# A change to a kernel

A Trainium2 kernel in raw Bass. Each change is traced through the code before it is run; then its result is given, and at the end why.

## The inputs

From the reference program:

~~~python
D_MODEL = 2048
BATCH = 1
SEQ = 256
DEPTH = 1
GRID_W = 64
CTX_LEN = 256
N_MIXERS = 3
N_MOD = 6
MLP_HIDDEN = 4 * D_MODEL
NORM_EPS = 1e-6
FNET_GROUPS = 8
FNET_GROUP_DIM = D_MODEL // FNET_GROUPS
HGRN_EXPAND = 128
HGRN_HEADS = D_MODEL // HGRN_EXPAND
HGRN_DK = HGRN_EXPAND
HGRN_DV = D_MODEL // HGRN_HEADS
HGRN_F = HGRN_HEADS * HGRN_DK
HGRN_CHUNK = 16
DIFF_HEAD_DIM = 128
DIFF_HEADS = D_MODEL // (2 * DIFF_HEAD_DIM)
DIFF_V_DIM = 2 * DIFF_HEAD_DIM
Q_BLOCK = 128
ROPE_BASE = 10000.0
F32 = jnp.float32
HEAD_DIM = 128
D_MIX = D_MODEL
GLA_HEADS = D_MIX // 2 // HEAD_DIM
GLA_DK = HEAD_DIM // 2
GLA_DV = HEAD_DIM
GLA_RANK = 16
GLA_TAU = 16.0
GLA_CHUNK = 64
FOX_HEADS = D_MIX // 4 // HEAD_DIM
FOX_BLOCK = 128
MEM_HEADS = 4
MEM_TOKENS = 256
N_OUT_HEADS = GLA_HEADS + FOX_HEADS + MEM_HEADS
D_FF = 4 * D_MODEL
EPS = 1e-6
_drawn_inputs = setup_inputs
def setup_inputs(seed=0):
    out = dict(first_inputs(seed))
    for name, value in second_inputs(seed + 1).items():
        if name != "x":
            out[name + "_2"] = value
    return out
def setup_inputs(seed=0):
    import zlib
    import numpy as np
    out = dict(_drawn_inputs(seed))
    spreads = {}
    factors = {'b_mod': 3.461,
     'attn_norm_g_2': 3.87,
     'fox_q_norm_g_2': 8.0,
     'fox_k_norm_g_2': 8.0,
     'mem_norm_g_2': 8.0,
     'mem_q_norm_g_2': 8.0,
     'mem_k_norm_g_2': 8.0,
     'out_norm_g_2': 6.7,
     'mlp_norm_g_2': 12.086}
    for name, (base, spread) in spreads.items():
        noise = np.random.default_rng([zlib.crc32(name.encode()), seed]).standard_normal(out[name].shape)
        drawn = base * np.exp(spread * noise) if base else spread * noise
        out[name] = __import__('jax').numpy.asarray(drawn.astype(out[name].dtype))
    for name, factor in factors.items():
        out[name] = (out[name] * factor).astype(out[name].dtype)
    return out
~~~

## The kernel

This version passes the check below. Parts that the changes do not touch are left out, as marked.

~~~python
from contextlib import ExitStack
import concourse.bass as bass
import numpy as np
from concourse import mybir
F32 = mybir.dt.float32
F32R = mybir.dt.float32r
U8 = mybir.dt.uint8
ALU = mybir.AluOpType
ACT = mybir.ActivationFunctionType
AX = mybir.AxisListType
P = 128
D = 2048
S = 256
HALVES = S // P
KT = D // P
FF = 4 * D
GC = 512
CH = 8
RAW = 8
FIRST = 12
QT = FF // D
GQ = D // GC
MODC = 1024
MODN = KT * D // MODC
QUAD = 4
QP = P // QUAD
SC1_QUADS = tuple(n for n in range(32) if n // QUAD not in (3, 7))
# ... lines 28 to 34 stand in the diff
GLA_TAU = 16.0
LEVELS = (128, 64, 32, 16, 8, 4, 2, 1, 0)
W_IN = dict(gq=0, gk=512, gv=1024, gg=2048, ga=3072, fq=3088, fk=3600, fv=4112, fg=4624, ff=5136, mq=5140, mg=5652)
VROW = dict(c=0, ng0=16, ng2=32, attn=48, mem=64, mlp=80, out=96, gab=112, fqg=116, fkg=117, mqg=118, mkg=119)
VROWS = 120
def program(nc, x, c, w_mod, b_mod, norm_g, w_mlp_in, w_mlp_out, fnet_w_out, mem, attn_g, w_in, gla_w2, gla_b,
            fox_b, fox_qg, fox_kg, mem_g, w_mem_kv, mem_qg, mem_kg, out_g, w_out, mlp_g, w_up, w_down,
            k_ident, k_dft, k_mask, k_levels, out):
    ctx = ExitStack()
    with ctx:
        sems = {}
        def sem(name):
            if name not in sems:
                sems[name] = ctx.enter_context(nc.semaphore(name))
            return sems[name]
        BASE = 16512
        KB = 1024
        O_WH, O_RAW = 0, 32 * KB
# ... lines 53 to 65 left out
        wh = at("wh", [P, CH, 2, GC], F32R, O_WH)
        wl = at("wl", [P, FIRST, 2, GC], F32R, O_RAW)
# ... lines 68 to 72 left out
        tmp = at("tmp", [P, 4, S], F32, O_TMP)
# ... lines 74 to 129 left out
        ps = ctx.enter_context(nc.psum_tensor("ps", [P, 8, 512], F32))
# ... lines 131 to 134 left out
        def rows(w):
            return w.rearrange("(kt p) n -> p kt n", p=P)
        def flat(ap):
            return ap.rearrange("p a b -> p (a b)")
# ... lines 139 to 141 left out
        C_MEM = C_SC1 + MODN
        C_G1 = C_MEM + 2 * CH + MODN
        C_FN = C_G1 + MODN
        C_SH2 = C_FN + GQ * CH + MODN
        C_ML1 = C_SH2 + MODN + HEAD
        G_MEM, G_FN, G_ML1 = 0, 2, 2 + GQ
        G_WIN = G_ML1 + 2 * QT * GQ
        G_WO = G_WIN + 12
# ... lines 150 to 162 stand in the diff
        def mod_part(n):
            return n % KT, n // KT
        def mod_c(c0, n):
# ... lines 166 to 179 stand in the diff
            if cc < C_ML1:
                return SLOT_AT[cc], USES[SLOT_AT[cc]].index(cc) + 1
            s, n = (cc - C_ML1) % RAW, (cc - C_ML1) // RAW
            return s, FIRST_USES[s] + n + 1
        def on_pe(cc):
            vec, n = MOD_TILE[cc]
            return n in PE_MOD.get(vec, ())
        def mod_used(cc):
            return sem("mod_pe" if on_pe(cc) else "mod_dve"), sum(1 for o in MOD_TILE if o <= cc and on_pe(o) == on_pe(cc))
# ... lines 189 to 199 left out
        def _(sp):
            def load(cc, view):
                s, use = slot_of(cc)
                before = USES[s][use - 2] if use > 1 else None
                if before in CHUNK_AT:
                    sp.wait_ge(sem("chunk_used"), CHUNK_AT[before] + 1)
                elif before is not None:
                    sp.wait_ge(*mod_used(before))
                sp.dma_start(raw_slot(s, view), view).then_inc(sem(f"raw_landed{s}"), 16)
            def raw_slot(s, view):
                return raw[:, s, :] if len(view.shape) == 2 else raw[:, s, :].rearrange("p (t n) -> p t n", t=2)
            def mod_view(vec, n):
                kt, half = mod_part(n)
                return w_mod[0, kt * P:(kt + 1) * P, vec * D + half * MODC:vec * D + (half + 1) * MODC]
            def weight(w, i, col):
                return rows(w)[:, 2 * i:2 * i + 2, col:col + GC]
            sp.dma_start(y[:, :, :], mem[0].rearrange("(a p) d -> p a d", p=P)).then_inc(sem("mem_in"), 16)
            row_loads(sp, 1)
            sp.dma_start(h[:, :, :], x[0].rearrange("(a p) d -> p a d", p=P)).then_inc(sem("x_in"), 16)
            for n in range(MODN):
                load(C_SC1 + n, mod_view(1, n))
            for m in range(2 * CH):
                load(chunk_c(m), weight(w_mem_kv, m % CH, (m // CH) * GC))
                for j in range(2):
                    load(chunk_c(m) + 1 + j, mod_view(0, 2 * m + j))
            for n in range(MODN):
                load(C_G1 + n, mod_view(2, n))
            for m in range(CH * G_FN, CH * G_ML1):
# ... lines 228 to 238 stand in the diff
                    sp.dma_start(raw[:, i, :].rearrange("p (t n) -> p t n", t=2),
                                 view_of(i)).then_inc(sem(f"raw_landed{i}"), 16)
            def mlp_loads(G0, w1, w2_):
                def quarter(q, first_group=0):
                    with sp.Fori(first_group, GQ) as g:
                        ring_group(q * 64 + g * 8 + CH * G0,
                                   lambda i: rows(w1)[:, 2 * i:2 * i + 2, bass.ds(q * D + g * GC, GC)])
                    with sp.Fori(0, GQ) as g:
# ... lines 247 to 256 stand in the diff
                    with sp.Fori(0, QT) as q:
                        quarter(q)
            mlp_loads(G_ML1, w_mlp_in[0], w_mlp_out[0])
            for k, (name, off) in enumerate(WIN_GROUPS):
                ring_group(CH * (G_WIN + k),
                           lambda i: rows(w_in)[:, 2 * i:2 * i + 2, W_IN[name] + off:W_IN[name] + off + GC])
            with sp.Fori(0, GQ) as g:
                ring_group(g * 8 + CH * G_WO,
                           lambda i: rows(w_out)[:, 2 * i:2 * i + 2, bass.ds(g * GC, GC)])
            mlp_loads(G_ML2, w_up, w_down)
            for g in range(GQ):
                sp.wait_ge(sem("evacuated"), G_ML2 + 2 * QT * GQ - GQ + g + 1)
                sp.dma_start(out[0].rearrange("(a p) d -> p a d", p=P)[:, :, g * GC:(g + 1) * GC],
                             h[:, :, g * GC:(g + 1) * GC]).then_inc(sem("stored"), 16)
            sp.wait_ge(sem("stored"), 16 * GQ)
        @block.gpsimd
        def _(pool):
# ... lines 274 to 289 left out
            pool.dma_start(mk_dram, flat(mkt[:, :, :])).then_inc(sem("mk_spilled"), 16)
            pool.wait_ge(sem("evacuated"), 2)
            pool.dma_start(mv_dram, flat(mvt[:, :, :])).then_inc(sem("mv_spilled"), 16)
# ... lines 293 to 299 left out
            pool.wait_ge(sem("evacuated"), G_ML1)
# ... lines 301 to 311 left out
            pool.dma_start(wsr[:, :, 0:16], rows(w_in)[:, :, W_IN["ga"]:W_IN["ga"] + 16]).then_inc(sem("narrow_in"), 16)
            pool.dma_start(wsr[:, :, 32:36], rows(w_in)[:, :, W_IN["ff"]:W_IN["ff"] + 4]).then_inc(sem("narrow_in"), 16)
            pool.dma_start(w2[:, :], gla_w2).then_inc(sem("narrow_in"), 16)
            for half in range(2):
                if half == 0:
                    pool.wait_ge(sem("slot_used"), 2 + MODN)
                else:
                    pool.wait_ge(sem("slot_used"), 3 + MODN)
                side_gain(2 + half, 3, half)
            pool.wait_ge(sem("slot_used"), 4 + MODN)
            pool.dma_start(mask[:, :, :], k_mask.rearrange("p (a s) -> p a s", a=HALVES)).then_inc(sem("att_const"), 16)
            pool.wait_ge(sem("h_piece"), 12)
            pool.dma_start(h_dram, flat(h[:, :, :])).then_inc(sem("h_spilled"), 16)
# ... lines 325 to 329 left out
            pool.dma_start(flat(mk[:, :, :]), mk_dram).then_inc(sem("mkv_in"), 16)
            pool.dma_start(flat(mv[:, :, :]), mv_dram).then_inc(sem("mkv_in"), 16)
# ... lines 332 to 334 left out
            pool.dma_start(flat(fcb[:, :, :]), fc_dram.rearrange("h s -> (h s)").rearrange("(o n) -> o n", o=1)
                           .to_broadcast([P, 4 * S])).then_inc(sem("fc_in"), 16)
            pool.dma_start(fcq[:, :].rearrange("p (h t) -> p h t", h=4),
                           fc_dram.rearrange("h (t p) -> p h t", p=P), allow_slow_non_contiguous=True).then_inc(sem("fc_in"), 16)
            pool.wait_ge(sem("mem_pv"), 1)
            pool.wait_ge(sem("h_spilled"), 16)
            pool.dma_start(flat(h[:, :, :]), h_dram).then_inc(sem("h_back"), 16)
# ... lines 342 to 361 stand in the diff
                        if beside:
                            beside(4 * t + j)
                last.then_inc(sem("chunk_used"), 1)
            def N_chunk(G, i, act, wide, s, split, bank=None, beside=None):
                pe.wait_ge(sem("w_lo"), split)
                par = G % 2
# ... lines 368 to 377 left out
                last.then_inc(sem("chunk_used"), 1)
            def bank_free(G):
                if not isinstance(G, int) or G >= 2:
                    pe.wait_ge(sem("evacuated"), G - 1)
            def transposes(build, src, rounds=range(4), drained=None):
                for half in range(HALVES):
                    pe.wait_ge(sem("dg_ready"), 2 * build + half + 1)
                for r in rounds:
                    if build == 0 and r:
                        pe.wait_ge(sem("xt_ready"), r)
                    elif r >= 2:
                        if drained is None:
                            pe.wait_ge(sem("xt_ready"), 4 * build + r - 1)
# ... lines 391 to 403 left out
            def mod_rows(vec, c0, n0, bank):
                mine = [n for n in PE_MOD[vec] if n // KT == n0 // KT]
                tiles = [(n % KT, mod_c(c0, n)) for n in range(n0, n0 + QUAD)]
                for _, cc in tiles:
                    s, r = slot_of(cc)
                    pe.wait_ge(sem(f"raw_landed{s}"), 16 * r)
                for col in range(2):
                    for j, (kt, cc) in enumerate(tiles):
                        last = mm(ps[j * QP:(j + 1) * QP, bank + col, :], silu32[:, kt, :],
                                  raw[:, slot_of(cc)[0], col * GC:(col + 1) * GC], start=n0 == mine[0],
                                  stop=n0 + QUAD - 1 == mine[-1], skip_group_check=True, tile_position=(0, j * QP))
                        if col == 1:
                            last.then_inc(mod_used(cc)[0], 1)
# ... lines 417 to 422 left out
            def mod_sum(a, bank, halves=(0, 1), kts=None, end=True):
                for kt in kts or range(8 * halves[0], 8 * halves[-1] + 8):
                    last = mm(ps[:, bank, kt:kt + 1], (acc[0], acc[1], acc2)[a][:, kt * P:(kt + 1) * P], ones[:, 0:1], start=True, stop=True,
                              skip_group_check=True)
                if end:
                    last.then_inc(sem("mod_mm"), 1)
# ... lines 429 to 456 left out
            for g in range(6):
# ... lines 458 to 460 left out
                if g == 2:
                    pe.wait_ge(sem("rows_folded"), 1)
# ... lines 463 to 468 left out
            pe.wait_ge(sem("rows_folded"), 2)
            def sh1_rows(m):
                if m % 2 == 1 and 2 * m + 1 in PE_MOD["sh1"]:
                    if m == CH + 1:
                        pe.wait_ge(sem("rows_folded"), 3)
                    mod_rows("sh1", C_MEM, 2 * m - 2, 6)
            for i in range(CH):
                if i % 2 == 0:
                    pe.wait_ge(sem("xt_ready"), 1 + i // 2)
                if i == 3:
                    pe.wait_ge(sem("const_set"), 2)
                    pe.wait_ge(sem("xt_ready"), 4)
# ... lines 481 to 486 left out
            for i in range(CH):
                if i == 0:
                    pe.wait_ge(sem("mod_out"), 1)
                if i == 5:
                    pe.wait_ge(sem("evacuated"), 1)
                    pe.wait_ge(sem("rows_folded"), 3)
# ... lines 493 to 516 left out
            pe.wait_ge(sem("rows_folded"), 4)
            pe.wait_ge(sem("mk_ln"), 1)
            dft_tokens(7, sum_pair(1, 1, range(4, 8)))
            pe.wait_ge(sem("evacuated"), 2)
# ... lines 521 to 528 left out
            pe.wait_ge(sem("rows_folded"), 6)
# ... lines 530 to 533 left out
            for n in (KT - 1, MODN - 1):
                pe.wait_ge(*mod_used(mod_c(C_G1, n)))
# ... lines 536 to 544 left out
            for n in (KT - 1, MODN - 1):
                pe.wait_ge(*mod_used(mod_c(C_FN, n)))
            mod_sum(1, 7)
            pe.wait_ge(sem("evacuated"), G_ML1 - 1)
            for n in (4, 8):
                mod_rows("sh2", C_SH2, n, 2)
            pe.wait_ge(sem("mod_out"), 3)
            transposes(1, h, drained="x1t_out")
# ... lines 553 to 567 stand in the diff
                    for i in range(CH):
                        if i % 2 == 0 and e == 0:
                            pe.wait_ge(sem("u_lo"), q * 4 + (ups + i // 2 + 1))
                        N_chunk(G0 + e, i, u, True, i, q * 64 + p * 16 + (CH * (G0 + 4 + e) + i + 1))
                def down_by_halves():
                    G = G0 + QT * 2 * GQ - 1
                    pe.wait_ge(sem("evacuated"), G - 1)
                    for half in range(HALVES):
                        for i in range(CH):
                            if half == 0:
                                pe.wait_ge(sem("w_lo"), CH * G + i + 1)
# ... lines 579 to 584 left out
                            if half == 1:
                                done.then_inc(sem("chunk_used"), 1)
# ... lines 587 to 593 left out
                def up(q, p, e, after=None):
                    pe.wait_ge(sem("evacuated"), q * 8 + p * 2 + (G0 + e - 1))
                    for i in range(CH):
                        if i % 2 == 0 and e == 0:
                            pe.wait_ge(sem("xt_ready"), 4 * build + (build == 3) + 1 + i // 2)
                        T_chunk(G0 + e, i, True, i, q * 64 + p * 16 + (CH * (G0 + e) + i + 1))
                        if after:
# ... lines 601 to 609 stand in the diff
                                up(q, p, e)
                    if last:
                        for p in range(2):
                            for e in range(2):
                                if p == 1 and e == 1:
                                    down_by_halves()
                                else:
                                    down(q, p, e)
                    else:
                        with pe.Fori(0, 2) as p:
                            for e in range(2):
                                down(q, p, e)
# ... lines 622 to 630 left out
            def g2_rows():
                pe.wait_ge(sem("slot_used"), 2 + MODN)
                gate_rows(1, (2, 3, 6, 7))
            def raw_turn(r, half):
                pe.wait_ge(sem("h_piece"), 4 + 4 * half + r + 1)
                if r == 3:
                    pe.wait_ge(sem("xt_ready"), 8 + 2)
# ... lines 638 to 644 left out
            pe.wait_ge(sem("evacuated"), G_WIN - 1)
# ... lines 646 to 653 left out
            def att_narrow():
                pe.wait_ge(sem("ws_lo"), 1)
                pe.wait_ge(sem("xt_ready"), 13)
# ... lines 657 to 721 left out
            for k, (name, off) in enumerate(WIN_GROUPS):
                G = G_WIN + k
                bank_free(G)
                for i in range(CH):
                    if k == 0 and i in (0, 1, 2, 4, 6):
                        pe.wait_ge(sem("xt_ready"), 8 + (i + 1 if i < 2 else i // 2 + 2))
# ... lines 728 to 771 left out
            def out_turn(g):
                pe.wait_ge(sem("evacuated"), G_WO + g + 1)
                if g:
                    pe.wait_ge(sem("xt_ready"), 13 + g)
# ... lines 776 to 781 left out
            for g in range(GQ):
                pe.wait_ge(sem("evacuated"), G_WO + g - 1 if g < GQ - 1 else G_WO)
# ... lines 784 to 789 left out
            def out_rest(i):
# ... lines 791 to 794 left out
        def _(act):
# ... lines 796 to 803 left out
            def hi(i, landed, used):
                act.wait_ge(sem(f"raw_landed{landed[0]}"), landed[1])
                if used is not None:
                    act.wait_ge(sem("chunk_used"), used)
                A(flat(wh[:, i, :, :]), raw[:, landed[0], :], ACT.Copy).then_inc(sem("w_hi"), 1)
            def hi_static(m):
                s, n = slot_of(chunk_c(m))
                hi(m % CH, (s, 16 * n), m - CH + 1 if m >= CH else None)
# ... lines 812 to 844 left out
            A(xn[:, 0, 0, :], h[:, 0, :], ACT.Copy, scale=rstd[:, 0:1]).then_inc(sem("xn_hi"), 1)
            act.wait_ge(sem("consts_in"), 16 * N_CONSTS)
            A(dfth[:, :, :], dft_raw[:, :, :], ACT.Copy).then_inc(sem("dft_hi"), 1)
            A(xn[:, 0, 1, :], h[:, 1, :], ACT.Copy, scale=rstd[:, 1:2]).then_inc(sem("xn_hi"), 1)
# ... lines 849 to 866 left out
            act.wait_ge(sem("chunk_used"), CH)
            A(flat(mksq[:, :, :]).rearrange("p (b n) -> p b n", b=2), ps[:, 0:2, :], ACT.Square).then_inc(sem("mksq_ready"), 1)
            A(flat(mkt[:, :, :]).rearrange("p (b n) -> p b n", b=2), ps[:, 0:2, :], ACT.Copy).then_inc(sem("evacuated"), 1)
# ... lines 870 to 877 left out
            act.wait_ge(sem("chunk_used"), 2 * CH)
            A(mvt[:, :, :], ps[:, 2:4, :], ACT.Copy).then_inc(sem("evacuated"), 1)
# ... lines 880 to 893 left out
            def fm_hi(g):
                act.wait_ge(sem("dft_d"), g + 1)
                A(xt[:, 2 * g:2 * g + 2, 0, :], ps[:, g % 2, :].rearrange("p (a b) -> p a b", a=2),
                  ACT.Copy).then_inc(sem("fm_hi"), 1)
# ... lines 898 to 908 left out
            for g in range(GQ):
                for m in range(CH * (G_FN + g) + 4, CH * (G_FN + g + 1) + (4 if g < GQ - 1 else 0)):
                    hi_static(m)
                act.wait_ge(sem("chunk_used"), CH * (G_FN + g + 1))
# ... lines 913 to 927 left out
            for r in range(4):
# ... lines 929 to 933 left out
                last.then_inc(sem("x1t_out"), 1)
            act.wait_ge(sem("x1t_out"), 4)
            def shifted_hi(r):
                act.wait_ge(sem("a2_ready"), 2 + r // 2)
                for j in range(4):
                    kt = 4 * r + j
                    last = A(xt[:, kt, 0, :], x1t[:, kt, :], ACT.Identity, bias=s2[:, kt:kt + 1])
                last.then_inc(sem("xt_hi"), 1)
            hi_static(CH * G_ML1)
            hi_static(CH * G_ML1 + 1)
            shifted_hi(0)
# ... lines 945 to 954 stand in the diff
                        act.wait_ge(sem("turned"), 12 + g + 1)
                        for n in range(4):
                            kt = 4 * g + n
                            last = A(xt[:, kt, 0, :], ps[:, 6 + n // 2, (n % 2) * S:(n % 2 + 1) * S], ACT.Copy,
                                     scale=v("mlp", 1, kt))
                        last.then_inc(sem("xt_hi"), 1)
                return step
            def mlp_quarter(G0, ups, q, first=None, last=False):
                def up(p, e, between=None):
                    hi_run(q * 64 + p * 16 + (CH * (G0 + e) + 4), between)
                    act.wait_ge(sem("chunk_used"), q * 64 + p * 16 + CH * (G0 + e + 1))
                    b0 = 4 * ((G0 + e) % 2)
# ... lines 967 to 974 stand in the diff
                    with act.Fori(0, 2) as p:
                        for e in range(2):
                            up(p, e)
                def down(p, e, final=False):
                    m0 = q * 64 + p * 16 + (CH * (G0 + 4 + e) + 4)
                    if final:
                        for j in range(4):
                            hi(4 + j, (4 + j, (m0 + (CH * (FIRST_USES[4 + j] - G_ML1) + 4)) * 2), m0 + (j - CH + 1))
                    else:
                        hi_run(m0)
                    if ups == 0 and not final:
                        act.wait_ge(sem("evacuated"), q * 8 + p * 2 + (G0 + 4 + e + 1))
                        for a in range(HALVES):
                            A(tmp[:, 2 * a:2 * a + 2, :].rearrange("p a b -> p (a b)"),
                              y[:, a, bass.ds(p * 1024 + e * GC, GC)], ACT.Square,
                              accum_out=ssq[:, a, bass.ds(p * 2 + e, 1)]).then_inc(sem("ysq"), 1)
                if last:
                    for p in range(2):
                        for e in range(2):
                            down(p, e, final=p == 1 and e == 1)
                else:
# ... lines 996 to 1002 stand in the diff
            def last_squares(a):
                if a == 0:
                    act.wait_ge(sem("half_out"), 1)
                else:
                    act.wait_ge(sem("evacuated"), G_WIN)
                A(flat(tmp[:, 0:2, :]), y[:, a, D - GC:], ACT.Square, accum_out=ssq[:, a, 3:4]).then_inc(sem("ysq"), 1)
# ... lines 1009 to 1036 left out
            A(wsh[:, :, :], wsr[:, :, :], ACT.Copy).then_inc(sem("ws_hi"), 1)
# ... lines 1038 to 1064 left out
            def gate_exp(k):
                act.wait_ge(sem("evacuated"), G_WIN + k + 1)
# ... lines 1067 to 1069 left out
            def gate_steps(k):
                n = k - 7
                def step(j):
# ... lines 1073 to 1082 left out
                    if j == (4 if k < 11 else 2):
                        act.wait_ge(sem("gate_out"), n)
                        A(u[:, 4 * (k - 8):4 * (k - 7), 0, :], gt[:, :, :], ACT.Copy).then_inc(sem("z_hi"), 1)
                return step
            for k in range(len(WIN_GROUPS)):
                G = G_WIN + k
# ... lines 1089 to 1117 left out
            for g in range(GQ):
                hi_run(CH * (G_WO + g) + 4, out_hi(g - 1) if g else gate_steps(len(WIN_GROUPS) - 1))
                act.wait_ge(sem("evacuated"), G_WO + g + 1)
# ... lines 1121 to 1128 left out
        def _(dve):
# ... lines 1130 to 1135 left out
            def lo(i, s, hi_value):
                dve.wait_ge(sem("w_hi"), hi_value)
                V.tensor_tensor(flat(wl[:, s, :, :]), raw[:, s, :], flat(wh[:, i, :, :]).bitcast(F32),
                                ALU.subtract).then_inc(sem("w_lo"), 1)
            def lo_static(m):
                lo(m % CH, slot_of(chunk_c(m))[0], m + 1)
# ... lines 1142 to 1147 left out
            def gemv(vec, c0, n, a):
# ... lines 1149 to 1157 left out
                V.scalar_tensor_tensor(out=t, in0=raw[:, s, :], scalar=siluc[:, kt:kt + 1], in1=t,
                                       op0=ALU.mult, op1=ALU.add).then_inc(mod_used(mod_c(c0, n))[0], 1)
            folds = [0]
            def fold(vec, c0, half, a, bank):
                dve.wait_ge(*mod_used(mod_c(c0, [n for n in PE_MOD[vec] if n // KT == half][-1])))
                dve.wait_ge(*summed[vec, half])
                t = (acc[0], acc[1], acc2)[a][:, half * MODC:(half + 1) * MODC].rearrange("p (b n) -> p b n", b=2)
                V.scalar_tensor_tensor(out=t, in0=ps[:, bank:bank + 2, :], scalar=1.0 / QP, in1=t,
                                       op0=ALU.mult, op1=ALU.add).then_inc(sem("rows_folded"), 1)
                folds[0] += 1
                summed[vec, half] = (sem("rows_folded"), folds[0])
# ... lines 1169 to 1186 left out
                last.then_inc(sem("xt_ready"), 1)
            def mod_vector(n, dst, bank):
                dve.wait_ge(sem("mod_mm"), n)
                V.tensor_copy(dst, ps[:, bank, 0:KT]).then_inc(sem("mod_out"), 1)
# ... lines 1191 to 1205 left out
            def normed_lo(a):
                dve.wait_ge(sem("xn_hi"), a + 1)
                V.scalar_tensor_tensor(out=xn[:, 1, a, :], in0=h[:, a, :], scalar=rstd[:, a:a + 1],
                                       in1=xn[:, 0, a, :].bitcast(F32), op0=ALU.mult,
                                       op1=ALU.subtract).then_inc(sem("xn_lo"), 1)
            for n in range(MODN):
                if n == 6:
# ... lines 1213 to 1216 left out
                    V.tensor_tensor(dftl[:, :, :], dft_raw[:, :, :], dfth[:, :, :].bitcast(F32),
                                    ALU.subtract).then_inc(sem("dft_lo"), 1)
# ... lines 1219 to 1227 left out
            for m in range(2 * CH):
# ... lines 1229 to 1231 left out
                if m == 2 * CH - 2:
                    dve.wait_ge(sem("mk_root"), 1)
                    dve.wait_ge(sem("evacuated"), 1)
# ... lines 1235 to 1254 left out
            def p_lo_first(g):
# ... lines 1256 to 1264 left out
                V.tensor_tensor(lo0, dc[:, :], hi0.bitcast(F32), ALU.subtract).then_inc(sem("p_lo"), 1)
# ... lines 1266 to 1275 left out
            def fm_lo(g):
                dve.wait_ge(sem("fm_hi"), g + 1)
                V.tensor_tensor(xt[:, 2 * g:2 * g + 2, 1, :], ps[:, g % 2, :].rearrange("p (a b) -> p a b", a=2),
                                xt[:, 2 * g:2 * g + 2, 0, :].bitcast(F32), ALU.subtract).then_inc(sem("fm_lo"), 1)
# ... lines 1280 to 1299 left out
            def y_block(g):
# ... lines 1301 to 1304 left out
                last.then_inc(sem("evacuated"), 1)
            for g in range(GQ):
                G = G_FN + g
# ... lines 1308 to 1315 left out
            def residual(n):
                a, b = divmod(n, 2)
                cols = slice(b * 1024, (b + 1) * 1024)
                V.scalar_tensor_tensor(out=h[:, a, cols], in0=y[:, a, cols], scalar=rstd[:, a:a + 1],
                                       in1=h[:, a, cols], op0=ALU.mult, op1=ALU.add).then_inc(sem("h_piece"), 1)
            dve.wait_ge(sem("acc2_seeded"), 16)
            def shift_half(half):
                dve.wait_ge(sem("mod_mm"), 4 + half)
                k8 = slice(8 * half, 8 * half + 8)
                V.tensor_copy(s2[:, k8], ps[:, 7 if half else 2, k8]).then_inc(sem("a2_ready"), 1)
                dve.wait_ge(sem("a2_ready"), 2 + half)
            def shifted_lo(r):
                dve.wait_ge(sem("x1t_out"), r + 1)
                dve.wait_ge(sem("xt_hi"), 4 + r + 1)
                for j in range(4):
                    kt = 4 * r + j
                    last = V.scalar_tensor_tensor(out=xt[:, kt, 1, :], in0=x1t[:, kt, :], scalar=s2[:, kt:kt + 1],
                                                  in1=xt[:, kt, 0, :].bitcast(F32), op0=ALU.add, op1=ALU.subtract)
                last.then_inc(sem("xt_ready"), 1)
# ... lines 1335 to 1338 left out
            dve.wait_ge(sem("evacuated"), G_ML1)
# ... lines 1340 to 1345 left out
            diagonals()
            for n in range(12, 16):
                gemv("sh2", C_SH2, n, 2)
            fold("sh2", C_SH2, 0, 2, 2)
            lo_static(CH * G_ML1)
            shift_half(0)
            shifted_lo(0)
# ... lines 1353 to 1368 stand in the diff
                    dve.wait_ge(sem("slot_in"), n * 16 + 48)
                    dve.wait_ge(sem("slot_used"), n + 1)
# ... lines 1371 to 1377 stand in the diff
                    n, b0 = q * 4 + p * 2 + (ups + e), 4 * ((G0 + e) % 2)
                    dve.wait_ge(sem("up_lo"), n + 1)
# ... lines 1380 to 1394 stand in the diff
                            up(p, e)
                def down(p, e, tail=False):
                    m0 = q * 64 + p * 16 + (CH * (G0 + 4 + e) + 4)
                    early = side and last and p == 1
                    if early and e == 0:
                        side_chunk(1, 0, 1)
                    if tail and not side:
# ... lines 1402 to 1415 left out
                    dve.wait_ge(sem("chunk_used"), q * 64 + p * 16 + CH * (G0 + 4 + e + 1))
# ... lines 1417 to 1426 left out
                    last_.then_inc(sem("evacuated"), 1)
# ... lines 1428 to 1435 left out
            def out_lo(g):
                def step(j):
                    if j == 2:
                        dve.wait_ge(sem("xt_hi"), 13 + g + 1)
                        for n in range(4):
                            kt = 4 * g + n
                            last = V.scalar_tensor_tensor(out=xt[:, kt, 1, :], in0=ps[:, 6 + n // 2, (n % 2) * S:(n % 2 + 1) * S],
                                                          scalar=v("mlp", 1, kt), in1=xt[:, kt, 0, :].bitcast(F32),
                                                          op0=ALU.mult, op1=ALU.subtract)
                        last.then_inc(sem("xt_ready"), 1)
                    if g == GQ - 1 and j == 5:
                        dve.wait_ge(sem("osqs"), 8)
                        link(V.tensor_reduce(ssm[:, :], ssq[:, :, 0:4], AX.X, ALU.add))
                        link(V.tensor_scalar(ssm[:, :], ssm[:, :], 1.0 / D, EPS, ALU.mult, ALU.add))
                        link(V.reciprocal(rsq[:, :], ssm[:, :]))
                return step
            def gated(g, half=slice(0, HALVES)):
                t = y[:, half, g * GC:(g + 1) * GC]
                V.tensor_tensor(t, t, acc[0][:, g * GC:(g + 1) * GC].rearrange("p (o n) -> p o n", o=1)
                                .to_broadcast([P, half.stop - half.start, GC]), ALU.mult).then_inc(sem("y_gated"), 1)
            def summed_half(a):
                if a == 0:
                    dve.wait_ge(sem("half_mm"), 1)
                else:
                    dve.wait_ge(sem("chunk_used"), CH * G_WIN)
                V.tensor_tensor(y[:, a, D - GC:], y[:, a, D - GC:], ps[:, 4 * ((G_WIN - 1) % 2) + a, :],
                                ALU.add).then_inc(sem("evacuated" if a else "half_out"), 1)
            def raw_residual(a, r):
                cols = slice(r * GC, (r + 1) * GC)
                V.scalar_tensor_tensor(out=h[:, a, cols], in0=y[:, a, cols], scalar=rstd[:, a:a + 1],
                                       in1=h[:, a, cols], op0=ALU.mult, op1=ALU.add).then_inc(sem("h_piece"), 1)
            def raw_lo(r, js=range(4), n=0):
# ... lines 1468 to 1473 left out
                last.then_inc(sem("xt_ready"), 1)
# ... lines 1475 to 1517 left out
            V.tensor_tensor(wsl[:, :, :], wsr[:, :, :], wsh[:, :, :].bitcast(F32), ALU.subtract).then_inc(sem("ws_lo"), 1)
# ... lines 1519 to 1534 left out
            def lvl_pre(n):
# ... lines 1536 to 1543 left out
                V.tensor_tensor(ek, ref, b1, ALU.subtract).then_inc(sem("lvl_d"), 1)
# ... lines 1545 to 1574 left out
            def gate_z(k):
                G = G_WIN + k
                dve.wait_ge(sem("chunk_used"), CH * G + CH)
                normed(zt[:, :, :], ps[:, 2 * (G % 2):2 * (G % 2) + 2, :]).then_inc(sem("evacuated"), 1)
# ... lines 1579 to 1589 left out
                        dve.wait_ge(sem("evacuated"), G_WIN + k + 1)
# ... lines 1591 to 1618 left out
            for k, (name, off) in enumerate(WIN_GROUPS):
                G = G_WIN + k
# ... lines 1621 to 1660 left out
                dve.wait_ge(sem("chunk_used"), CH * G + CH)
                src = ps[:, 2 * (G % 2):2 * (G % 2) + 2, :]
                if name == "gq":
                    normed(qg[:, :, :], src, by=float(64) ** -0.5).then_inc(sem("evacuated"), 1)
# ... lines 1665 to 1667 left out
                    normed(into[name][:, :, :], src).then_inc(sem("evacuated"), 1)
# ... lines 1669 to 1672 left out
                    last.then_inc(sem("evacuated"), 1)
# ... lines 1674 to 1694 left out
            for g in range(GQ):
                G = G_WO + g
                lo_run(CH * G + 4, out_lo(g - 1) if g else gate_steps(len(WIN_GROUPS) - 1))
                dve.wait_ge(sem("chunk_used"), CH * (G + 1))
# ... lines 1699 to 1702 left out
                                ALU.add).then_inc(sem("evacuated"), 1)
# ... lines 1704 to 1746 left out
~~~

## The check

Each version is built for the chip and then run in the instruction-level simulator with its race detector on. The run must end, and the outputs must be finite and agree with the reference within bounds. A version can fail by a data race, a semaphore race, a deadlock, NaN or inf, wrong values, a read of memory that it has not written, or a refusal by the build. The simulator fills memory that was never written with NaN and refuses most reads of bytes that still belong to an earlier tile.

## Change 1, to the kernel above

~~~diff
--- before.py
+++ after.py
@@ -28,7 +28,7 @@
 G1_QUADS = tuple(n for n in range(32) if n // QUAD in (0, 2, 3, 4, 6, 7))
 SH1_QUADS = tuple(n for n in range(32) if n // QUAD in (2, 6))
 SH2_QUADS = tuple(n for n in range(32) if n // QUAD in (1, 2, 4, 5))
-HEAD = 4
+HEAD = 8
 PE_MOD = dict(sc1=SC1_QUADS, sh1=SH1_QUADS, g1=G1_QUADS, sh2=SH2_QUADS)
 EPS = 1e-6
 NEG = -1e30
@@ -150,13 +150,18 @@
         G_ML2 = G_WO + GQ
         def fn_bank(g):
             return 2 - 2 * (g % 2)
+        TAIL = [("chunk", 0), ("tile", 16), ("tile", 17), ("tile", 18), ("tile", 19), ("chunk", 1), ("tile", 20), ("tile", 21),
+                ("tile", 22), ("tile", 23), ("chunk", 2), ("chunk", 3), ("tile", 24), ("tile", 25), ("chunk", 4), ("tile", 26),
+                ("tile", 27), ("chunk", 5), ("tile", 28), ("tile", 29), ("chunk", 6), ("tile", 30), ("tile", 31), ("chunk", 7)]
+        def pair_part(j):
+            return j // 4 % 2, j % 4 + 4 * (j // 8)
         def chunk_c(m):
             if m < CH * G_FN:
                 return C_MEM + 3 * m
             if m < CH * G_ML1:
                 return C_FN + 2 * (m - CH * G_FN)
             if m < CH * G_ML1 + HEAD:
-                return C_SH2 + KT + (QUAD + 1) * (m - CH * G_ML1)
+                return C_SH2 + KT + TAIL.index(("chunk", m - CH * G_ML1))
             return m - CH * G_ML1 + C_ML1
         def turn_bank(build, r):
             return 4 + 2 * (r % 2) if build else 2
@@ -166,14 +171,14 @@
             if c0 == C_MEM:
                 return C_MEM + 3 * (n // 2) + 1 + n % 2
             if c0 == C_SH2 and n >= KT:
-                return c0 + n + (n - KT) // QUAD + 1
+                return c0 + KT + TAIL.index(("tile", n))
             return C_FN + 2 * n + 1 if c0 == C_FN else c0 + n
         CHUNK_AT = {chunk_c(m): m for m in range(CH * G_ML1 + HEAD)}
         MOD_TILE = {mod_c(c0, n): (vec, n) for vec, c0 in (("sc1", C_SC1), ("sh1", C_MEM), ("g1", C_G1), ("sc2", C_FN), ("sh2", C_SH2))
                     for n in range(MODN)}
         SLOT_AT = {cc: cc % FIRST for cc in range(C_SH2 + KT)}
         SLOT_AT |= {chunk_c(CH * G_ML1 + j): j for j in range(HEAD)}
-        SLOT_AT |= {mod_c(C_SH2, n): HEAD + n % (FIRST - HEAD) for n in range(KT, MODN)}
+        SLOT_AT |= {mod_c(C_SH2, n): 4 + n % 4 if n // QUAD == 5 else 8 + n % 4 for n in range(KT, MODN)}
         USES = [[cc for cc in range(C_ML1) if SLOT_AT[cc] == s] for s in range(FIRST)]
         FIRST_USES = [len(USES[s]) - (s < HEAD) for s in range(FIRST)]
         def slot_of(cc):
@@ -228,11 +233,16 @@
                 n = m - CH * G_FN
                 load(chunk_c(m), weight(fnet_w_out[0], n % CH, (n // CH) * GC))
                 load(chunk_c(m) + 1, mod_view(4, n))
-            for n in range(MODN):
-                if n >= KT and n % QUAD == 0:
-                    i = (n - KT) // QUAD
-                    load(chunk_c(CH * G_ML1 + i), weight(w_mlp_in[0], i, 0))
+            def pair_chunk(j):
+                e, i = pair_part(j)
+                return weight(w_mlp_in[0], i, e * GC)
+            for n in range(KT):
                 load(mod_c(C_SH2, n), mod_view(3, n))
+            for kind, n in TAIL:
+                if kind == "chunk":
+                    load(chunk_c(CH * G_ML1 + n), pair_chunk(n))
+                else:
+                    load(mod_c(C_SH2, n), mod_view(3, n))
             def ring_group(m0, view_of, part=range(CH)):
                 for i in part:
                     sp.wait_ge(sem("chunk_used"), m0 + (i - RAW + 1))
@@ -247,10 +257,8 @@
                         ring_group(q * 64 + g * 8 + CH * (G0 + 4),
                                    lambda i: rows(w2_)[:, bass.ds(q * KT + 2 * i, 2), bass.ds(g * GC, GC)])
                 if G0 == G_ML1:
-                    for i in range(HEAD, CH):
-                        sp.wait_ge(*mod_used(USES[i][-1]))
-                        ring_group(CH * G0, lambda i: rows(w1)[:, 2 * i:2 * i + 2, 0:GC], (i,))
-                    quarter(0, 1)
+                    ring_group(CH * (G0 + 1), lambda i: pair_chunk(CH + i))
+                    quarter(0, 2)
                     with sp.Fori(1, QT) as q:
                         quarter(q)
                 else:
@@ -342,20 +350,20 @@
         @block.tensor
         def _(pe):
             mm = nc.tensor.matmul
-            def T_chunk(G, i, wide, s, split, beside=None):
+            def T_chunk(G, i, wide, s, split, beside=None, bank=None, at=None):
                 pe.wait_ge(sem("w_lo"), split)
                 par = G % 2
                 for t in range(2):
                     kt = 2 * i + t
                     for j in range(4):
-                        a, b = wh[:, i, t, j * P:(j + 1) * P], wl[:, s, t, j * P:(j + 1) * P]
+                        a, b = wh[:, i if at is None else at, t, j * P:(j + 1) * P], wl[:, s, t, j * P:(j + 1) * P]
                         first, end = kt == 0, kt == KT - 1
                         if wide:
                             o = ps[:, 4 * par + j, :]
                             mm(o, a, flat(xt[:, kt, :, :]), start=first, stop=end, skip_group_check=True)
                             last = mm(o[:, 0:S], b, xt[:, kt, 0, :], start=False, stop=end, skip_group_check=True)
                         else:
-                            o = ps[:, 2 * par + j // 2, (j % 2) * S:(j % 2 + 1) * S]
+                            o = ps[:, (2 * par if bank is None else bank) + j // 2, (j % 2) * S:(j % 2 + 1) * S]
                             mm(o, a, xt[:, kt, 0, :], start=first and j % 2 == 0, stop=False, skip_group_check=True)
                             mm(o, a, xt[:, kt, 1, :], start=False, stop=False, skip_group_check=True)
                             last = mm(o, b, xt[:, kt, 0, :], start=False, stop=end, skip_group_check=True)
@@ -553,15 +561,21 @@
             pe.wait_ge(sem("rows_folded"), 7)
             pe.wait_ge(sem("evacuated"), G_ML1)
             mod_sum(2, 2, (0,))
-            pe.wait_ge(sem("x1t_out"), 3)
-            mod_rows("sh2", C_SH2, 16, 4)
-            def shift_rest(i):
-                if i == 0:
-                    mod_rows("sh2", C_SH2, 20, 4)
-                if i == HEAD - 2:
-                    pe.wait_ge(*mod_used(mod_c(C_SH2, MODN - 1)))
-                    pe.wait_ge(sem("x1t_out"), 4)
-                    mod_sum(2, 7, (1,))
+            pe.wait_ge(sem("x1t_out"), 4)
+            mod_rows("sh2", C_SH2, 16, 6)
+            def first_pair():
+                pe.wait_ge(sem("evacuated"), G_ML1)
+                for j in range(2 * CH):
+                    e, i = pair_part(j)
+                    if e == 0 and i % 2 == 0:
+                        pe.wait_ge(sem("xt_ready"), 4 + 1 + i // 2)
+                    T_chunk(G_ML1 + e, i, e == 0, j % CH, CH * G_ML1 + j + 1, bank=4, at=j % CH)
+                    if j == 0:
+                        mod_rows("sh2", C_SH2, 20, 6)
+                    if j == CH - 2:
+                        pe.wait_ge(*mod_used(mod_c(C_SH2, MODN - 1)))
+                        pe.wait_ge(sem("rows_folded"), 8)
+                        mod_sum(2, 7, (1,))
             def mlp(G0, build, ups, between=None):
                 def down(q, p, e):
                     pe.wait_ge(sem("evacuated"), q * 8 + p * 2 + (G0 + 4 + e - 1))
@@ -601,9 +615,11 @@
                             after(i)
                 def quarter(q, first=False, last=False):
                     if first:
-                        for p in range(2):
+                        if between:
+                            first_pair()
+                        for p in range(1 if between else 0, 2):
                             for e in range(2):
-                                up(q, p, e, (shift_rest if between else out_rest) if p == 0 and e == 0 else None)
+                                up(q, p, e, out_rest if p == 0 and e == 0 else None)
                     else:
                         with pe.Fori(0, 2) as p:
                             for e in range(2):
@@ -945,10 +961,6 @@
             shifted_hi(1)
             hi_static(CH * G_ML1 + 2)
             hi_static(CH * G_ML1 + 3)
-            def shift_rest(j):
-                if j == 1:
-                    shifted_hi(2)
-                    shifted_hi(3)
             def out_hi(g):
                 def step(j):
                     if j == 1:
@@ -967,8 +979,27 @@
                     A(tmp[:, :, :], ps[:, b0:b0 + 4, S:2 * S], ACT.Copy).then_inc(sem("up_lo"), 1)
                     act.wait_ge(sem("up_sq"), q * 4 + p * 2 + (ups + e + 1))
                     A(u[:, bass.ds(p * 8 + 4 * e, 4), 0, :], tmp[:, :, :], ACT.Copy).then_inc(sem("u_hi"), 1)
-                if first:
-                    for p in range(2):
+                def first_pair():
+                    for j in range(4, 8):
+                        hi_static(CH * G0 + j)
+                    shifted_hi(2)
+                    shifted_hi(3)
+                    for j in range(8, 16):
+                        hi_static(CH * G0 + j)
+                    act.wait_ge(sem("chunk_used"), CH * G0 + 12)
+                    A(tmp[:, :, :], ps[:, 0:4, S:2 * S], ACT.Copy).then_inc(sem("up_lo"), 1)
+                    act.wait_ge(sem("up_sq"), 1)
+                    A(u[:, 0:4, 0, :], tmp[:, :, :], ACT.Copy).then_inc(sem("u_hi"), 1)
+                    for j in range(16, 20):
+                        hi_static(CH * G0 + j)
+                    act.wait_ge(sem("chunk_used"), CH * G0 + 16)
+                    A(flat(tmp[:, :, :]).rearrange("p (b n) -> p b n", b=2), ps[:, 4:6, :], ACT.Copy).then_inc(sem("up_lo"), 1)
+                    act.wait_ge(sem("evacuated"), G0 + 2)
+                    A(u[:, 4:8, 0, :], tmp[:, :, :], ACT.Copy).then_inc(sem("u_hi"), 1)
+                if isinstance(q, int) and q == 0:
+                    if ups == 0:
+                        first_pair()
+                    for p in range(1 if ups == 0 else 0, 2):
                         for e in range(2):
                             up(p, e, first if p == 0 and e == 0 else None)
                 else:
@@ -996,7 +1027,7 @@
                     with act.Fori(0, 2) as p:
                         for e in range(2):
                             down(p, e)
-            mlp_quarter(G_ML1, 0, 0, first=shift_rest)
+            mlp_quarter(G_ML1, 0, 0)
             with act.Fori(1, QT - 1) as q:
                 mlp_quarter(G_ML1, 0, q)
             mlp_quarter(G_ML1, 0, QT - 1, last=True)
@@ -1353,16 +1384,13 @@
             lo_static(CH * G_ML1 + 1)
             shifted_lo(1)
             lo_static(CH * G_ML1 + 2)
+            lo_static(CH * G_ML1 + 3)
             for n in range(24, 32):
                 if n == 25:
-                    fold("sh2", C_SH2, 1, 2, 4)
+                    fold("sh2", C_SH2, 1, 2, 6)
                 gemv("sh2", C_SH2, n, 2)
-            lo_static(CH * G_ML1 + 3)
-            def shift_rest(j):
-                if j == 1:
-                    shift_half(1)
-                    shifted_lo(2)
-                    shifted_lo(3)
+                if n % 2 == 1:
+                    lo_static(CH * G_ML1 + 4 + (n - 24) // 2)
             def mlp_quarter(G0, ups, q, side, onto, first=False, last=False):
                 def side_chunk(p, e, down):
                     n = q * 8 + p * 2 + (e + 4 * down)
@@ -1371,7 +1399,7 @@
                     t = acc[0][:, e * MODC:(e + 1) * MODC]
                     V.scalar_tensor_tensor(out=t, in0=slot[:, :], scalar=siluc[:, bass.ds(q * 4 + p + 2 * down, 1)], in1=t,
                                            op0=ALU.mult, op1=ALU.add).then_inc(sem("slot_used"), 1)
-                def up(p, e, between=None):
+                def up(p, e, between=None, squared=1):
                     lo_run(q * 64 + p * 16 + (CH * (G0 + e) + 4), between)
                     if side:
                         side_chunk(p, e, 0)
@@ -1380,15 +1408,41 @@
                     V.tensor_tensor(tmp[:, :, :], ps[:, b0:b0 + 4, 0:S], tmp[:, :, :], ALU.add).then_inc(sem("evacuated"), 1)
                     dve.wait_ge(sem("evacuated"), q * 8 + p * 2 + (G0 + e + 1))
                     V.scalar_tensor_tensor(out=tmp[:, :, :], in0=tmp[:, :, :], scalar=0.0, in1=tmp[:, :, :],
-                                           op0=ALU.max, op1=ALU.mult).then_inc(sem("up_sq"), 1)
+                                           op0=ALU.max, op1=ALU.mult).then_inc(sem("up_sq"), squared)
                     dve.wait_ge(sem("u_hi"), n + 1)
                     w = bass.ds(p * 8 + 4 * e, 4)
                     V.tensor_tensor(u[:, w, 1, :], tmp[:, :, :], u[:, w, 0, :].bitcast(F32),
                                     ALU.subtract).then_inc(sem("u_lo"), 1)
+                def first_pair():
+                    shift_half(1)
+                    shifted_lo(2)
+                    shifted_lo(3)
+                    for j in range(8, 16):
+                        lo_static(CH * G0 + j)
+                    side_chunk(0, 0, 0)
+                    dve.wait_ge(sem("up_lo"), 1)
+                    V.tensor_tensor(tmp[:, :, :], ps[:, 0:4, 0:S], tmp[:, :, :], ALU.add).then_inc(sem("evacuated"), 1)
+                    dve.wait_ge(sem("evacuated"), G0 + 1)
+                    V.scalar_tensor_tensor(out=tmp[:, :, :], in0=tmp[:, :, :], scalar=0.0, in1=tmp[:, :, :],
+                                           op0=ALU.max, op1=ALU.mult).then_inc(sem("up_sq"), 1)
+                    dve.wait_ge(sem("u_hi"), 1)
+                    V.tensor_tensor(u[:, 0:4, 1, :], tmp[:, :, :], u[:, 0:4, 0, :].bitcast(F32), ALU.subtract).then_inc(sem("u_lo"), 1)
+                    for j in range(16, 20):
+                        lo_static(CH * G0 + j)
+                    side_chunk(0, 1, 0)
+                    dve.wait_ge(sem("up_lo"), 2)
+                    tmp2 = flat(tmp[:, :, :]).rearrange("p (b n) -> p b n", b=2)
+                    V.scalar_tensor_tensor(out=tmp2, in0=tmp2, scalar=0.0, in1=ps[:, 4:6, :],
+                                           op0=ALU.max, op1=ALU.mult).then_inc(sem("evacuated"), 1)
+                    dve.wait_ge(sem("u_hi"), 2)
+                    V.tensor_tensor(u[:, 4:8, 1, :], tmp[:, :, :], u[:, 4:8, 0, :].bitcast(F32),
+                                    ALU.subtract).then_inc(sem("u_lo"), 1)
                 if first:
-                    for p in range(2):
+                    if side:
+                        first_pair()
+                    for p in range(1 if side else 0, 2):
                         for e in range(2):
-                            up(p, e, None if p or e else shift_rest if side else out_lo(GQ - 1))
+                            up(p, e, None if p or e else out_lo(GQ - 1), 2 if side and (p, e) == (1, 0) else 1)
                 else:
                     with dve.Fori(0, 2) as p:
                         for e in range(2):
~~~

### Trace

1. Hunks in diff order.
 - `HEAD` 4→8: `C_ML1`, `CHUNK_AT`, `FIRST_USES`.
 - `TAIL`, `pair_part`, `chunk_c`, `mod_c`, `SLOT_AT`: order and raw slots of the last 24 loads.
 - SP: `TAIL` loads, `ring_group(CH * (G0 + 1), ...)`, `quarter(0, 2)`.
 - `T_chunk`: parameters `bank`, `at`.
 - PE: sh2 rows move to banks 6 and 7; `first_pair` interleaves two up groups, wide in banks 0–3 and narrow in banks 4–5.
 - ACT: `shift_rest` removed, `first_pair` added (`wh`, `tmp`, `u`; `up_lo`, `u_hi`).
 - DVE: `lo_static` 3–7 moved among the gemvs, fold on bank 6, `first_pair` added (`tmp`, `u`; `up_sq`, `evacuated`, `u_lo`), `squared=2`.

2. Counts. `TAIL` holds 8 chunks and 16 tiles, 24 = (32−16)+8, so `C_ML1` follows exactly. Chunk j<8 takes slot j. Chunk 8 has cc = C_ML1+8, so s=0, n=1 and use FIRST_USES+2. FIRST_USES[0] is len−1, so that is len+1: the first ring load after the table. Chunk 16 is one more. This closes on the `slot_of` line.

3. Slots. If C_SC1 is 0, then C_SH2=176 and tiles 4–7 sit in slots 0–3, 8–11 in 4–7, 12–15 in 8–11. Tiles 16–19 go to 8–11, 20–23 to 4–7, 24–27 and 28–31 to 8–11. Each `load` waits on the slot's previous user through `USES`, whatever that base is. Chunk 4 follows tile 20, chunk 7 follows tile 23.

4. Is there a cycle in the tail? DVE's gemv 24 needs tile 24 in slot 8, freed by PE's `mod_rows(..., 16, 6)`, which needs `x1t_out` 4 only. The fold at n=25 needs tile 23, used by `mod_rows` 20 after PE's j=0. That needs lo 0 and `xt_ready` 5, both earlier on DVE. lo 4 needs hi 4, and chunk 4 needs tile 20 used. Tile 28 needs gemv 24, tile 30 needs gemv 26; both precede lo 6. PE at j=6 waits for gemv 31 and fold 8, and DVE reaches both before needing `mod_mm` 5 in `shift_half(1)`. j=7 needs lo 7, after gemv 31. No cycle.

5. PSUM. G_ML1 = 2+4 = 6, so wide e=0 uses banks 0–3 and narrow e=1, with bank=4, uses banks 4 and 5. The sh2 rows use 6 and 7. `x1t_out` 4 drains the transposes from 4–7. The `mod_sum` into bank 7 waits `rows_folded` 8, after the fold has read banks 6–7. Bank 2, read by `shift_half(0)`, is overwritten only after `xt_ready` 5, later on DVE. The start flags are safe too: the Trainium skill's PSUM page says that `first_mm` clears a bank on the written quadrants, and between `mod_rows` 16 and 20 only banks 0–3 are written. Closed.

6. Pair order. j=0–3 are e0 i0–3, j=4–7 are e1 i0–3, j=8–11 are e0 i4–7, j=12–15 are e1 i4–7. SP's `pair_chunk(CH + i)` matches. `at=j % CH` matches the `m % CH` that `hi_static` writes. Ring chunk 8+i waits `chunk_used` CH*G_ML1+i+1, so slot i is released. `xt_ready` waits are 5, 6, 7, 8 at i=0, 2, 4, 6 of e0; e1 follows them. Group e0 ends at j=11, and ACT waits CH*G0+12. Closed.

7. Counts of `up_sq`: e0 adds 1, e1 none, (1,0) adds 2, making 3. ACT at p=1, e=0 waits 0+2+(0+0+1)=3. `evacuated` reaches G0+1, then G0+2; PE's up(0,1,0) waits G0+1. `tmp2` uses one PSUM input (`ps[:, 4:6, :]`) and one SBUF input, which is legal for VectorE.

8. The single buffer `tmp`, e=0 half. ACT writes `tmp` (`up_lo` 1). DVE adds, squares (`up_sq` 1), ACT copies it to `u[:, 0:4, 0, :]` (`u_hi` 1), and DVE runs `V.tensor_tensor(u[:, 0:4, 1, :], tmp[:, :, :], ...)`, a read of `tmp`, incrementing `u_lo`. Each of these is chained by its wait.

9. The e=1 half. ACT next writes `A(flat(tmp[:, :, :])..., ps[:, 4:6, :], ACT.Copy)`. Is that write ordered after DVE's subtraction that reads `tmp`? ACT's waits between its `u_hi` increment and the write are those in `hi` for chunks 16–19, and `chunk_used` CH*G0+16.
 - `hi` waits `raw_landed` and `chunk_used` CH*G0+9 to +12. SP issues those loads on the same `chunk_used` values.
 - `chunk_used` +16 comes from PE's j=15, needing `w_lo` CH*G_ML1+16, that is lo 15. DVE runs lo 8–15 before `side_chunk(0, 0, 0)`, so before the add, the square and the subtraction.
 - PE's `first_pair` waits on no `u_lo`, and on `evacuated` only at its start, at G_ML1.
 ACT's own `up_sq` 1 covers the square, not the subtraction, which itself waits for `u_hi`. No printed chain leads from the subtraction to the overwrite.

10. What ordered this formerly? The generic `up` also has no `u_lo` wait before its `tmp` write. There DVE's `lo_run` for e=1 covered chunks 12–19 after the subtraction of e=0, and `chunk_used` for the end of e=1 needed `w_lo` of chunks 12–15. That chain DVE → PE → ACT carried the order. The new DVE order moves lo 12–15 ahead of the subtraction; only lo 16–19 follow it, and chunk 15 does not need them. The order is lost.

11. Would it hit in time? ACT runs four 1024-element copies between `u_hi` and the overwrite, while DVE needs one 1024-element subtraction, so the values probably survive. That is timing, not order: the Trainium skill's overview says the engines run in parallel and synchronize only through semaphores.

12. Remaining places. The next `tmp` write, in up(1, 0), waits for `chunk_used` CH*G0+24, which needs lo 20–23, issued on DVE after the e=1 subtraction: ordered. The e=1 square waits `up_lo` 2, and ACT's copy waits `evacuated` G0+2: ordered. The side slots' memory and the Pool waits around them are left out; their counts n=0 and 1 are unchanged.

13. Weighing. Loads, slots, banks and counts close, with no deadlock found. One fault stands on every schedule as a missing order: ACT's e=1 write of `tmp` against DVE's e=0 subtraction reading `tmp`. The forecast is a data race report on `tmp`, with values likely right otherwise.

Verdict before the run: it fails with a data race (chance of passing: 10 in 100).

### Result

The version failed with a data race.

~~~text
RaceCondition: Single-core race (core 0)
WRITE(tmp_58) without proper synchronization with prior op READ(tmp_58) which is DVE instruction #317, but this WRITE is only synchronized with DVE instructions through #316.
Prior Instruction I-12705 : DVE TensorTensor wait:S[u_hi]>=1 out=[dt.float32r@u_54_set+256:[[8192, 128], [512, 4], [1, 256]]] in=[dt.float32@tmp_58_set:[[1024, 128], [1, 1024]], dt.float32@u_54_set:[[8192, 128], [512, 4], [1, 256]]] op=AluOpType.subtract  update:S[u_lo]++1
Current Instruction I-10027 : ACT Activation wait:S[chunk_used]>=64 out=[dt.float32@tmp_58_set:[[1024, 128], [1, 1024]]] in=[dt.float32@ps_set+2048:[[4096, 128], [1, 1024]], 0, 1, 0] func=ActivationFunctionType.Copy  update:S[up_lo]++1
~~~

## Trying a fix

Step 9 found this fault. I-12705 is DVE's subtraction in `first_pair`, incrementing `u_lo` to 1; I-10027 is ACT's copy of banks 4 and 5 into `tmp`, behind `chunk_used` 64 = CH*6+16. The repair makes ACT wait for that `u_lo` first.

~~~diff
--- before.py
+++ after.py
@@ -993,4 +993,5 @@
                     for j in range(16, 20):
                         hi_static(CH * G0 + j)
+                    act.wait_ge(sem("u_lo"), 1)
                     act.wait_ge(sem("chunk_used"), CH * G0 + 16)
                     A(flat(tmp[:, :, :]).rearrange("p (b n) -> p b n", b=2), ps[:, 4:6, :], ACT.Copy).then_inc(sem("up_lo"), 1)
~~~

`u_lo` 1 is raised by the subtraction itself, so the overwrite follows the read. That subtraction needs only `u_hi` 1, which ACT has already issued, so no cycle arises. The second `u_lo` increment needs `u_hi` 2, later on ACT, hence no semaphore race. The next `tmp` write is ordered through chunks 20 to 23. What remains is a fault in left-out side slots or memory overlaps, hidden by the first report. Chance of passing: 84 in 100.

The patched version passed the check.

The run confirms that the missing order was the fault and that no further one shows in the simulator; the patched version was not run on a chip. The patch cures the fault: `u_lo` 1 comes from the subtraction itself. It gives up only the overlap of ACT's second copy into `tmp` with that subtraction and keeps the new pair order. The wait could as well stand directly before the copy, after `chunk_used`.

## Why change 1 failed

The deciding rule is the check's: a write must be synchronized with the prior read of the same bytes. The Trainium skill's overview calls unsynced concurrent access to the same memory a real hazard. Before the change, the splits of the second group's last four chunks likely followed the subtraction, and `chunk_used` carried that order to ACT. The chip has nothing to hold ACT back; whether data is hit there is not run.

The trace in hindsight. Steps 9 and 10 decided it and hold: the pair and the missing wait are the ones reported, and the lost path fits them.

Step 4 is false in "needs `x1t_out` 4 only": `mod_rows` also waits `raw_landed` for each tile. The conclusion holds: with `C_SC1` equal to 0, as step 3 assumes because its line is left out, tiles 16–19 reuse slots 8–11 from tiles 12–15, whose gemvs come earlier on DVE.

Step 1 is loose in two places: only the sh2 rows 16 to 23 move to banks 6 and 7, while rows 4 to 11 stay on banks 2 and 3, and `lo_static` for chunk 3 now stands before the gemv loop, with only chunks 4 to 7 among the gemvs. Nothing later rested on either.

Steps 10 and 12, and the fix's sentence on chunks 20 to 23, rested on the left-out body of `lo_run`. Step 11's survival of the values is a guess from timing and stays open. The patched version adds only the wait and passes, so the slots, banks, counts and absence of a deadlock hold in the simulator.

To carry over. When work is moved ahead of a read of a reused scratch buffer, recheck the order of the next write to that buffer: a semaphore count that once implied the read may no longer do so, and an overwriter on another engine, as ACT is here, then needs some wait that can pass only after that read, on the read's own increment or on a later one that follows from it.
